# One Hymba layer step with memory attention and a PEER expert layer

A Trainium2 kernel in raw Bass, and a series of changes to it. Each change is traced through the code, then its result is given.

The kernel runs a mixing layer, memory attention and a PEER expert layer over 1,024 prompt tokens and 64 sample tokens, with one instruction stream per engine and hand-written semaphores. In the PEER part, 144 hidden blocks (16 query blocks, then 128 expert blocks) are multiplied on the tensor engine in three token groups each and moved out of PSUM by the ScalarE, and the expert blocks are stored to `hid_d`, while the Vector engine selects experts and the gates are built into `gs`. Each expert block is then loaded by `expert_in`, split into high and low parts by `expert_high` and `expert`, and multiplied in quads whose sums go into `acc`. SBUF is laid out by hand with a cursor that is set back several times, so late buffers such as `vh0`, `vh1` and `acc` lie on the bytes of earlier ones such as `gs`, `xh` and `ur`. Counting semaphores (`hidden`, `gelu`, `u_lo`, `v_hi`, `gated` and others) order each reuse behind the last reader.

## The inputs

The reference program's inputs, by name, type and shape:

~~~text
x_prompt: float32 [1, 1024, 1024]
x_sample: float32 [8, 8, 1024]
mem_prompt: float32 [1, 256, 1024]
cache_swa_k: float32 [1, 8, 128, 2, 64]
cache_swa_v: float32 [1, 8, 128, 2, 64]
cache_mem_k: float32 [1, 8, 256, 4, 128]
cache_mem_v: float32 [1, 8, 256, 4, 128]
norm_mix_g: float32 [1, 1024]
w_in: float32 [1, 1024, 1792]
ln_v_g: float32 [1, 512]
ln_v_b: float32 [1, 512]
spatial_w: float32 [1, 4, 128, 128]
spatial_b: float32 [1, 4, 128]
attn_sinks: float32 [1, 8]
rel_bias: float32 [32, 8]
norm_a_out_g: float32 [1, 512]
norm_b_out_g: float32 [1, 512]
w_out: float32 [1, 1024, 1024]
norm_mem_g: float32 [1, 1024]
norm_memsrc_g: float32 [1, 1024]
w_mq: float32 [1, 1024, 512]
w_mk: float32 [1, 1024, 512]
w_mv: float32 [1, 1024, 512]
w_mo: float32 [1, 512, 1024]
norm_ffn_g: float32 [1, 1024]
peer_wq: float32 [1, 1024, 2048]
peer_keys: float32 [1, 8, 2, 128, 128]
peer_u: float32 [1, 16384, 1024]
peer_v: float32 [1, 16384, 1024]
norm_final_g: float32 [1024]
~~~

## The kernel

This version passes the check below. Parts that the changes do not touch are left out, as marked.

~~~python
import numpy as np
import concourse.bass as bass
from concourse import mybir
from concourse.alu_op_type import AluOpType as ALU
F32 = mybir.dt.float32
F32R = mybir.dt.float32r
U32 = mybir.dt.uint32
ACT = mybir.ActivationFunctionType
AX = mybir.AxisListType
D = 1024
DC = D // 128
SEQ, DEC_B, DEC_L = 1024, 8, 8
SAMPLE = DEC_B * DEC_L
T = SEQ + SAMPLE
NT = SEQ // 128
GRP = 4
NH, NKV, HD = 8, 2, 64
MIXC = 512
KV = NKV * HD
IN_COLS = 2 * MIXC + NH * HD + 2 * KV
Q0, K0 = 2 * MIXC, 2 * MIXC + NH * HD
WIN = 128
SKEYS = WIN + DEC_L
NMEM, MH, MD = 256, 4, 128
MW = MH * MD
PH, PK, TOPK = 8, 128, 16
HK = PH * TOPK
NEG = -1e30
GONE = -3.0e38
EPS = 1e-6
BUCKETS = 32
TOEP = 384
TG = [(0, 364), (364, 364), (728, 360)]
NG = len(TG)
NQB = 2 * PH
NB = NQB + PK
SELECT0 = NQB + 2
PICK = 5
PICKED = SELECT0 + PICK * (NT + 1)
GATE0 = PICKED + 2
QUADS = T // 4
GATE1 = GATE0 + QUADS // 4
HALF = 16
QUAD = 4
TURN = GATE1 + 3
NQUAD = PK // QUAD
OGRP = 2 * (NT + 1)
O_BANKS = 6
C_ID, C_FLIP, C_TRIL, C_BD, C_IOTA, C_OH, C_MASK, C_ROW = 0, 128, 256, 384, 448, 576, 960, 1344
C_W = C_ROW + SAMPLE
def width(t):
    return SAMPLE if isinstance(t, int) and t == NT else 128
def hymba_step_kernel(nc, x, mem, kTc, vc, mkTc, mvc, swa_k_old, swa_v_old, gains, rows, final, w_in, w_out,
                      wsT, wsS, sbias, sbiasS, rel, sinks, w_mq, w_mk, w_mv, w_mo, wq, keysT, u_t, v_w,
                      consts, y, swa_kp, swa_vp, mem_k, mem_v, swa_ks, swa_vs, chunk_v):
    toep_d = nc.dram_tensor("toeplitz_rows", [NH, TOEP], F32).ap()
    x3_d = nc.dram_tensor("x_before_peer", [T, D], F32).ap()
    hid_d = nc.dram_tensor("hidden_after_gelu", [PK, 128, T], F32).ap()
    gates_d = nc.dram_tensor("gates", [QUADS // HALF, 128, PK, 4 * HALF], F32).ap()
    base0 = nc.sbuf_base
    end = nc.sbuf_usable_end
    cursor = [base0]
    def sb(name, shape, dt=F32):
        size = int(np.prod(shape[1:])) * 4
        at = (cursor[0] + 31) // 32 * 32
        cursor[0] = at + size
        assert cursor[0] <= end, (name, cursor[0] - end)
        return nc.alloc_sbuf_tensor_at(name, shape, dt, offset=at)
    cst = sb("cst", [128, C_W])
    gain = sb("gain", [128, 6, DC])
    half = sb("half", [128, 8])
    ssq = sb("ssq", [128, 16])
    rst = sb("rst", [128, 16])
    var = sb("var", [128, 16])
    zero8 = sb("zero8", [128, 8])
    ident = cst[:, C_ID:C_ID + 128]
    common = cursor[0]
    xres = sb("xres", [128, NT + 1, D])
    xn = sb("xn", [128, D])
    xT = sb("xT", [128, DC, 128])
    sq = sb("sq", [128, D])
    sink = sb("sink", [128, NH])
    ab = cursor[0]
    win = sb("win", [128, DC, IN_COLS])
    wout = sb("wout", [128, DC, D])
# ... lines 86 to 92 left out
    PT = sb("PT", [128, NH, 2, 128])
# ... lines 94 to 109 left out
    kTc_s = sb("kTc_s", [128, DEC_B, WIN])
    cursor[0] = ab
    vc_s = sb("vc_s", [128, DEC_B, KV])
    vnew = sb("vnew", [DEC_L, DEC_B, KV])
# ... lines 114 to 118 left out
    oTs = sb("oTs", [HD, 512])
    next_w = cursor[0]
    assert next_w + 2 * DC * MW * 4 <= ab + DC * IN_COLS * 4
    cursor[0] = ab
    mkT = sb("mkT", [128, MH, NMEM])
    mkv = sb("mkv", [128, 2, 2, MW])
# ... lines 125 to 127 left out
    mxb = sb("mxb", [128, 4, MH])
    assert cursor[0] <= next_w
    cursor[0] = next_w
    wmk = sb("wmk", [128, DC, MW])
    wmv = sb("wmv", [128, DC, MW])
# ... lines 133 to 138 left out
    xnc = wmk[:, 2:4, :].rearrange("p a b -> p (a b)")
    cursor[0] = common
    gs = sb("gs", [128, 2, PK, 4 * HALF])
    oneA = sb("oneA", [128, 2, 4, 128], F32R)
    plain = sb("plain", [128, 2, 4, 128])
    oneB = sb("oneB", [128, 2, 4, 2, 128], F32R)
    after_g = cursor[0]
    cursor[0] = common
    skey = sb("skey", [128, NT + 2, 2 * PH, PK])
    assert cursor[0] <= after_g
    cursor[0] = after_g
    xh = sb("xh", [128, DC, T], F32R)
    xl = sb("xl", [128, DC, T], F32R)
    after_x = cursor[0]
    ur = sb("ur", [128, 2, D])
    uh = sb("uh", [128, 2, D], F32R)
    ul = sb("ul", [128, 2, D], F32R)
    hid = sb("hid", [128, 2, T])
    at_sel = cursor[0]
    kys = sb("kys", [128, 2 * PH, PK])
    cursor[0] = at_sel
    selT = sb("selT", [128, 3, T])
    at_v16 = cursor[0]
    v16 = sb("v16", [128, 2 * PH, TOPK])
    i16 = sb("i16", [128, 2 * PH, TOPK], U32)
    top = sb("top", [128, PH, TOPK])
    pos = sb("pos", [128, PH, TOPK], U32)
    prow = sb("prow", [128, 2, HK], U32)
    i16f = sb("i16f", [128, PH, TOPK])
    sel = sb("sel", [128, 2, 3, HK])
    gsum = sb("gsum", [128, 2, PH])
    after_small = cursor[0]
    cursor[0] = at_v16
    gh = sb("gh", [128, T], F32R)
    assert cursor[0] <= after_small
    cursor[0] = common
    vr = sb("vr", [128, 2, D])
    act_in = sb("act_in", [128, 2, T])
    gate_in = sb("gate_in", [128, 2, T])
    vh0 = sb("vh0", [128, QUAD, D], F32R)
    vl0 = sb("vl0", [128, QUAD, D], F32R)
    w0a = sb("w0a", [128, 2, 2 * T], F32R)
    fgain = sb("fgain", [128, D])
    stack = sb("stack", [128, SAMPLE])
    assert cursor[0] <= after_g
    cursor[0] = after_g
    vh1 = sb("vh1", [128, QUAD, D], F32R)
    vl1 = sb("vl1", [128, QUAD, D], F32R)
    w1 = sb("w1", [128, QUAD, 2 * T], F32R)
    assert cursor[0] <= after_x
    cursor[0] = after_x
    acc = sb("acc", [128, NT + 1, D])
    w0b = sb("w0b", [128, 2, 2 * T], F32R)
    vh, vl = (vh0, vh1), (vl0, vl1)
    def wboth(par, j):
        return w1[:, j, :] if par else (w0a, w0b)[j // 2][:, j % 2, :]
    O_ORDER = [NT] + list(range(NT))
    Y_ORDER = [0, 1, 2, 3, NT, 4, 5, 6, 7]
    def slot(t):
        return (t + 1) % (NT + 1)
    cursor[0] = common
    yo = sb("yo", [128, 2, D])
    ysq = sb("ysq", [128, D])
    ps = nc.alloc_psum_tensor("ps", [128, 8, 512], F32)
    def banks(a, n):
        return ps[:, a:a + n, :].rearrange("p a b -> p (a b)")
    sems = {}
    def sem(name):
        if name not in sems:
            sems[name] = nc.alloc_semaphore(name)
        return sems[name]
    def need(e, name, value):
        if not (isinstance(value, int) and value <= 0):
            e.wait_ge(sem(name), value)
    class Chain:
        def __init__(self, e, name):
            self.e, self.name, self.base, self.k, self.off = e, name, 0, 0, 0
        def __call__(self, ins):
            self.mark(ins)
            self.wait()
        def mark(self, ins):
            ins.then_inc(sem(self.name), 1)
            self.k += 1
        def wait(self):
            self.e.wait_ge(sem(self.name), self.off + (self.base + self.k))
        def enter(self, i, start, per):
            self.base += self.k - start * per
            self.k = 0
            self.off, self.per = i * per, per
        def leave(self, end):
            assert self.k == self.per, (self.name, self.k, self.per)
            self.base += end * self.per
            self.k, self.off = 0, 0
    class Drained:
        def __init__(self, e):
            self.e = e
        def __call__(self, ins):
            self.e.drain()
        def mark(self, ins):
            pass
        def wait(self):
            self.e.drain()
    SEEN = []
    def seen(e, name):
        e.sem_inc(sem(name), 1)
        if name not in SEEN:
            SEEN.append(name)
    def wide(ap, n):
        return ap.unsqueeze(len(ap.shape)).to_broadcast([*ap.shape, n])
    CONSTS_IN = 16 * 3
    def known(t, v):
        return isinstance(t, int) and t == v
    LAST = NT
# ... lines 252 to 403 left out
    def at(ap, t):
        return ap[:, t, :] if isinstance(t, int) else ap[:, bass.ds(t, 1), :].squeeze(1)
    def x_square(e, m, src, p, col, name):
        e.drain()
        need(e, "a_rstd", m)
        nc.scalar.activation(sq[0:p, :], src, ACT.Square, accum_out=ssq[0:p, col:col + 1]).then_inc(sem(name), 1)
# ... lines 410 to 414 left out
    def a_act(e, t, n):
        p = width(t)
        if t is not None:
# ... lines 418 to 439 left out
            if sample:
                e.wait_ge(sem("a_rstd"), NT + 1)
                m_square(e, 0)
                e.wait_ge(sem("s_ot"), 1)
                nc.scalar.activation(oTs[:], ps[0:HD, 6, :], ACT.Copy).then_inc(sem("s_ot_sb"), 1)
        if n is not None:
# ... lines 446 to 461 left out
            if not known(n, 0):
                e.wait_ge(sem("a_kT"), n)
                nc.scalar.activation(kTa[:, 0:WIN], kTa[:, WIN:2 * WIN], ACT.Copy)
                e.drain()
            nc.scalar.activation(kTa[:, WIN:WIN + np_], ps[:, 5, 0:np_], ACT.Copy).then_inc(sem("a_kT"), 1)
        if t is not None and n is None:
            e.drain()
            y_squares(e, t, p)
        m = 0 if n is None and t is None else (None if n is None else n + 1)
# ... lines 471 to 476 left out
    def rsqrt_mean(ch, src, dst, mean, p, c0, c1):
        ch(nc.gpsimd.tensor_scalar(var[0:p, c0:c1], src, mean, EPS, ALU.mult, ALU.add))
        return nc.gpsimd.tensor_tensor(dst, var[0:p, c0:c1], half[0:p, 0:c1 - c0], ALU.pow)
# ... lines 480 to 501 left out
    def gained(dst, src, which, p, lo, cnt):
        return nc.vector.tensor_tensor(dst[:, lo:lo + cnt, 0:p],
                                       src.rearrange("p (c t) -> p c t", t=128)[:, lo:lo + cnt, 0:p],
                                       wide(gain[:, which, lo:lo + cnt], p), ALU.mult)
# ... lines 506 to 629 left out
    def m_turn_dve(e):
        e.wait_ge(sem("a_yt"), NT + 1)
        e.wait_ge(sem("a_out"), NT * 2)
        for k in range(2):
            gained(yT, banks(0, 2), 1, SAMPLE, k * 4, 4).then_inc(sem("a_yT"), 1)
        m_scaled(e, 1)
        m_gained(e, 1)
        for k in range(2):
            c = slice(k * 512, k * 512 + 512)
            e.wait_ge(sem("a_out"), NT * 2 + k + 1)
            nc.vector.tensor_tensor(xres[0:SAMPLE, NT, c], xres[0:SAMPLE, NT, c], ps[0:SAMPLE, 2 + k, :],
                                    ALU.add).then_inc(sem("a_xmid"), 1)
    def setup_pe(e):
        e.wait_ge(sem("const_in"), CONSTS_IN)
        nc.tensor.matmul(ps[0:NH, 4, 0:TOEP], relS[:, :], cst[0:BUCKETS, C_OH:C_OH + TOEP], start=True,
                         stop=True).then_inc(sem("toep_mm"), 1)
# ... lines 646 to 676 left out
    def s_bias_dve(e):
        e.wait_ge(sem("s_bias_mm"), 1)
        for k in range(4):
            nc.vector.tensor_copy(biasS[:, 2 * k:2 * k + 2, :],
                                  ps[0:SAMPLE, 4 + k, 0:2 * SKEYS].rearrange("p (h s) -> p h s", h=2)).then_inc(sem("s_bias"), 2)
    def memx(m):
        return PT[:, 4 * m:4 * m + 4, :, :].rearrange("p a b c -> p (a b c)")
# ... lines 684 to 700 left out
    def m_keys(e, m):
# ... lines 702 to 706 left out
        i.then_inc(sem("m_ktr"), 1)
    def m_square(e, m):
        e.wait_ge(sem(f"mem_in_{m}"), 16)
        need(e, "m_rstd", m)
        e.drain()
        nc.scalar.activation(sq[:], memx(m), ACT.Square, accum_out=ssq[:, 0:1]).then_inc(sem("m_ssq"), 1)
    def m_act(e, m):
        for k in range(2):
            e.wait_ge(sem("m_mm"), m * 2 + k + 1)
            nc.scalar.activation(mkv[:, m, k, :], ps[:, 2 + 2 * m + k, :], ACT.Copy).then_inc(sem("m_kv"), 1)
    def m_keys_act(e, m):
        e.wait_ge(sem("m_ktr"), m + 1)
        nc.scalar.activation(mkT[:, :, m * 128:(m + 1) * 128], ps[:, 4 + 3 * m, :].rearrange("p (h t) -> p h t", h=MH),
                             ACT.Copy).then_inc(sem("m_kT"), 1)
# ... lines 721 to 736 left out
    ORD = [0, NT] + list(range(1, NT))
    def b_steps():
        real = lambda i: i if 0 <= i <= NT else None
        return [(real(i - 2), real(i - 1), real(i), real(i - 4)) for i in range(NT + 3)]
# ... lines 741 to 831 left out
    def b_square(e, m):
        if m <= NT:
            mp = width(ORD[m])
            if m == 1:
                e.wait_ge(sem("a_xmid"), (NT + 1) * 2)
            need(e, "b_rstd", m)
            nc.scalar.activation(sq[0:mp, :], xres[0:mp, ORD[m], :], ACT.Square, accum_out=ssq[0:mp, 0:1]).then_inc(sem("b_xssq"), 1)
    def x_square_of(e, c):
        p = width(ORD[c])
        e.wait_ge(sem("b_xmid"), (c + 1) * 2)
        need(e, "c_rstd", c)
        e.drain()
        nc.scalar.activation(sq[0:p, :], xres[0:p, ORD[c], :], ACT.Square, accum_out=ssq[0:p, 8:9]).then_inc(sem("c_xssq"), 1)
    def x_high(e, c):
        e.wait_ge(sem("c_xf"), c + 1)
        nc.scalar.activation(xh[:, :, cols(ORD[c])], xf[:, :, 0:width(ORD[c])], ACT.Copy).then_inc(sem("xh_ready"), 1)
    def b_act(e, t, q, x, c):
# ... lines 849 to 876 left out
        if x is not None:
            e.drain()
            b_square(e, x + 2)
        if t == NT:
# ... lines 881 to 888 left out
    def x_pool(e, ch, c):
# ... lines 890 to 892 left out
        rsqrt_mean(ch, ssq[0:p, 8:9], rst[0:p, 8:9], 1.0 / D, p, 8, 9).then_inc(sem("c_rstd"), 1)
    def b_scaled(e, x):
        if x <= NT:
            px = width(ORD[x])
            e.wait_ge(sem("b_rstd"), x + 1)
            need(e, "b_tx", x)
            nc.vector.tensor_scalar(xn[0:px, :], xres[0:px, ORD[x], :], rst[0:px, 0:1], None, ALU.mult).then_inc(sem("b_xn"), 1)
# ... lines 900 to 918 left out
    def b_dve(e, ch, t, q, x, c):
        if c is not None:
            x_gained(e, c, 0)
        if t is not None:
            p = width(ORD[t])
            e.wait_ge(sem("b_pt"), t + 1)
            need(e, "b_pv", t)
            nc.vector.tensor_copy(PTb[:, 0:2, :, 0:p].rearrange("p a b c -> p (a b) c"),
                                  ps[:, 6, :].rearrange("p (a c) -> p a c", c=128)[:, :, 0:p]).then_inc(sem("b_ptV"), 1)
        if c is not None:
            x_low(e, c)
        if t is not None and t >= 1:
            x_scaled(e, t - 1)
        if x is not None:
            e.wait_ge(sem("b_tx"), x + 1)
            if x == 0:
                e.wait_ge(sem("m_mm"), 4)
            need(e, "b_qmm", x)
            for k in range(2):
                gained(xT, banks(0, 2), 2, width(ORD[x]), k * 4, 4).then_inc(sem("b_xT"), 1)
            b_scaled(e, x + 1)
        if t is not None:
            e.wait_ge(sem("b_pv"), t + 1)
            nc.vector.tensor_copy(oTb[:, :, 0:p], ps[:, 3, :].rearrange("p (h t) -> p h t", h=MH)[:, :, 0:p]).then_inc(sem("b_oT"), 1)
        if q is not None:
            pq = width(ORD[q])
            e.wait_ge(sem("b_s"), q + 1)
            ch(nc.vector.tensor_reduce(mxb[0:pq, 0, :], banks(4, 2)[0:pq, :].rearrange("p (h s) -> p h s", h=MH), AX.X, ALU.max))
            nc.vector.tensor_scalar(mxb[0:pq, 1, :], mxb[0:pq, 0, :], -1.0, None, ALU.mult).then_inc(sem("b_stat"), 1)
            e.wait_ge(sem("b_exp"), (q + 1) * MH)
            ch(nc.vector.reciprocal(mxb[0:pq, 3, :], mxb[0:pq, 2, :]))
            nc.vector.tensor_tensor(Pm[0:pq, :, :], Pm[0:pq, :, :], wide(mxb[0:pq, 3, :], NMEM), ALU.mult).then_inc(sem("b_p"), 1)
        if t == NT:
            x_gained(e, NT - 1, 0)
            x_low(e, NT - 1)
        if t is not None:
            for k in range(2):
                c_ = slice(k * 512, k * 512 + 512)
                e.wait_ge(sem("b_out"), t * 2 + k + 1)
                nc.vector.tensor_tensor(xres[0:p, ORD[t], c_], xres[0:p, ORD[t], c_], ps[0:p, 6 + k, :], ALU.add).then_inc(sem("b_xmid"), 1)
        if t == NT:
            x_scaled(e, NT)
            x_gained(e, NT, 6)
            x_low(e, NT)
    def cols(t):
        return slice(t * 128, t * 128 + width(t))
    def h_bank(g, k):
        return (g * NG + k) % 4
# ... lines 967 to 1017 left out
    def h_pe(e):
# ... lines 1019 to 1034 left out
        def gating(t, blocks):
            for j in range(blocks):
                hidden_block(e, GATE0 + t * 8 + j, GATE0 + j, t * 32 + j * 4)
# ... lines 1038 to 1040 left out
        gating(NT, 4)
        for g in range(GATE1, NB):
            hidden_block(e, g, g)
    def split_high(e, g):
# ... lines 1045 to 1047 left out
    def quad_gates(n, part):
        return ps[:, 4 + 2 * (n % 2):6 + 2 * (n % 2), :].rearrange("p b (t s j) -> p s j (b t)", t=2, s=2)[:, part, :, :]
    def kept(n):
        s = n % HALF * 4
        return gs[:, n // HALF % 2, :, s:s + 4]
# ... lines 1053 to 1058 left out
    def operand_high(e, n):
        e.wait_ge(sem("c_plain"), n + 1)
        need(e, "c_g", n - 1)
        for k in range(4):
            tok = slice(4 * n + k, 4 * n + k + 1)
            i = nc.scalar.activation(oneB[:, n % 2, k, 0, :], plain[:, n % 2, k, :], ACT.Copy, scale=gh[:, tok].bitcast(F32))
        i.then_inc(sem("c_high"), 1)
# ... lines 1066 to 1072 left out
    def operand_next(e, n):
        if n + 2 < QUADS:
            operand_high(e, n + 2)
    def gates_out(e, hf):
        e.wait_ge(sem("c_free"), (hf + 1) * HALF)
        e.dma_start(gates_d[hf], gs[:, hf % 2, :, :]).then_inc(sem(f"gates_out_{hf % 2}"), 16)
    def h_act(e):
        e.sem_inc(sem("c_selT_turn"), 1)
        for g in range(NB):
            for k, (o, w) in enumerate(TG):
                e.wait_ge(sem("hidden"), g * NG + k + 1)
                if k == 0 and g >= 2:
                    if g - 2 < NQB:
                        e.wait_ge(sem("keys_mm"), (g - 1) * 3)
                    else:
                        e.wait_ge(sem(f"hid_out_{g % 2}"), (g - NQB) // 2 * 16)
                if GATE0 <= g < GATE1:
                    gates_high(e, (g - GATE0) * 4 + k)
                    operand_next(e, (g - GATE0) * 4 + k)
                nc.scalar.activation(hid[:, g % 2, o:o + w], ps[:, h_bank(g, k), 0:w],
                                     ACT.Copy if g < NQB else ACT.Gelu_apprx_tanh).then_inc(sem("gelu"), 1)
                if k == 0 and GATE0 + 4 <= g <= GATE1 and (g - GATE0) % 4 == 0:
                    gates_out(e, (g - GATE0) // 4 - 1)
            if g + 2 < NB:
                split_high(e, g + 2)
            if GATE0 <= g < GATE1:
                gates_high(e, (g - GATE0) * 4 + 3)
                operand_next(e, (g - GATE0) * 4 + 3)
            t, j = divmod(g - SELECT0, PICK)
            if 0 <= t <= NT and j == 3:
                p = width(t)
                e.wait_ge(sem("c_cen"), t + 1)
                nc.scalar.activation(sel[0:p, t % 2, 2, :], sel[0:p, t % 2, 2, :], ACT.Exp).then_inc(sem("c_exp"), 1)
            if 1 <= t <= NT and j == PICK - 1:
                picks_kept(e, t - 1)
            if g == PICKED:
                picks_kept(e, NT)
                nc.scalar.activation(gh[:], selT[:, 2, :], ACT.Copy).then_inc(sem("gh_ready"), 1)
            if g == PICKED + 1:
                operand_high(e, 0)
                operand_high(e, 1)
            if TURN < g <= TURN + QUAD:
                expert_high(e, g - TURN - 1)
    def split_low(e, g):
        e.wait_ge(sem("u_hi"), g + 1)
        nc.gpsimd.tensor_tensor(ul[:, g % 2, :], ur[:, g % 2, :], uh[:, g % 2, :].bitcast(F32), ALU.subtract).then_inc(sem("u_lo"), 1)
    def h_pool(e):
        for g in range(2, NB):
            split_low(e, g)
    def top16(ch, out16, idx16, vals, cnt):
        for k in range(cnt):
            nc.vector.max(out16[:, k, 0:8], vals[:, k, :])
        ch.wait()
        for k in range(cnt):
            nc.vector.max_index(idx16[:, k, 0:8], out16[:, k, 0:8], vals[:, k, :])
        ch.wait()
        for k in range(cnt):
            nc.vector.match_replace(out=vals[:, k, :], in_to_replace=out16[:, k, 0:8], in_values=vals[:, k, :], imm_value=GONE)
        ch.wait()
        for k in range(cnt):
            nc.vector.max(out16[:, k, 8:16], vals[:, k, :])
        ch.wait()
        for k in range(cnt):
            nc.vector.max_index(idx16[:, k, 8:16], out16[:, k, 8:16], vals[:, k, :])
        ch.wait()
    def picks(e, ch, t, between):
        p = width(t)
        own = skey[0:p, t + 1, :, :]
        flat = own.rearrange("p c n -> p (c n)")
        spare = skey[0:p, t, :, :].rearrange("p c n -> p (c n)")
        cand = flat.rearrange("p (h n) -> p h n", h=PH)
        top16(ch, v16[0:p], i16[0:p], own, 2 * PH)
        between()
        v16v = v16[0:p, :, :].rearrange("p (h s) k -> p h s k", s=2)
        i16v = i16[0:p, :, :].rearrange("p (h s) k -> p h s k", s=2)
        ch(nc.vector.tensor_tensor(flat.rearrange("p (h a b) -> p h a b", h=PH, a=TOPK), wide(v16v[:, :, 0, :], TOPK),
                                   v16v[:, :, 1, :].unsqueeze(2).to_broadcast([p, PH, TOPK, TOPK]), ALU.add))
        top16(ch, top[0:p], pos[0:p], cand, PH)
        need(e, "c_selt", t - 1)
        g2 = sel[0:p, t % 2, 2, :].rearrange("p (h k) -> p h k", h=PH)
        nc.vector.tensor_tensor(g2, top[0:p, :, :], top[0:p, :, 0:1].to_broadcast([p, PH, TOPK]), ALU.subtract).then_inc(sem("c_cen"), 1)
# ... lines 1154 to 1172 left out
    def h_dve(e, ch):
        e.wait_ge(sem("x3_out"), (NT + 1) * 16)
        for n in range(3 * NQB):
            c, q = divmod(n, 3)
            e.wait_ge(sem("keys_mm"), n + 1)
            if q < 2:
                nc.vector.tensor_copy(skey[:, 1 + 4 * q:5 + 4 * q, c, :],
                                      ps[:, 4 + n % 4, :].rearrange("p (t k) -> p t k", t=4)).then_inc(sem("keys_sb"), 1)
            else:
                nc.vector.tensor_copy(skey[0:SAMPLE, NT + 1, c, :], ps[0:SAMPLE, 4 + n % 4, 0:128]).then_inc(sem("keys_sb"), 1)
        e.wait_ge(sem("keys_sb"), 3 * NQB)
        for t in range(NT + 1):
            picks(e, ch, t, (lambda: softmaxed(e, ch, t - 1)) if t else (lambda: None))
        softmaxed(e, ch, NT)
        e.wait_ge(sem("c_selT"), NT + 1)
        e.wait_ge(sem("gh_ready"), 1)
        ch(nc.vector.tensor_tensor(selT[:, 2, :], selT[:, 2, :], gh[:].bitcast(F32), ALU.subtract))
        iota = cst[:, C_IOTA:C_IOTA + 128]
        def operands(n):
            need(e, "c_g", n - 1)
            tok = slice(4 * n, 4 * n + 4)
            if n >= 2:
                e.wait_ge(sem("c_high"), n - 1)
            nc.vector.tensor_tensor(plain[:, n % 2, :, :], iota.unsqueeze(1).to_broadcast([128, 4, 128]),
                                    wide(selT[:, 1, tok], 128), ALU.is_equal).then_inc(sem("c_plain"), 1)
            nc.vector.tensor_tensor(oneA[:, n % 2, :, :], iota.unsqueeze(1).to_broadcast([128, 4, 128]),
                                    wide(selT[:, 0, tok], 128), ALU.is_equal)
            e.wait_ge(sem("c_plain"), n + 1)
            nc.vector.tensor_tensor(oneB[:, n % 2, :, 1, :], plain[:, n % 2, :, :], wide(selT[:, 2, tok], 128),
                                    ALU.mult).then_inc(sem("c_low"), 1)
        def gates_low(n):
            e.wait_ge(sem("c_ghi"), n + 1)
            nc.vector.tensor_tensor(kept(n), kept(n), quad_gates(n, 1), ALU.add).then_inc(sem("c_free"), 1)
        operands(0)
        operands(1)
        for n in range(QUADS):
            if n + 2 < QUADS:
                operands(n + 2)
            gates_low(n)
    def output_quad(e, qd, par):
        e.wait_ge(sem("v_lo"), (qd + 1) * QUAD)
        e.wait_ge(sem("w_lo"), (qd + 1) * QUAD)
        for k in range(OGRP):
            t, h = O_ORDER[k // 2], k % 2
            if known(qd, 0) and k < O_BANKS:
                if k == 0:
                    e.wait_ge(sem("gelu"), NB * NG)
            else:
                e.wait_ge(sem("added"), qd * OGRP + k - O_BANKS + 1)
            c = slice(h * 512, (h + 1) * 512)
            if t == NT:
                parts = [(wboth(par, b)[:, SEQ:SEQ + 2 * SAMPLE], v_[par][:, b, c]) for b in range(QUAD) for v_ in (vh, vl)]
            else:
                low = T + SAMPLE + t * 128
                parts = [(wboth(par, b)[:, o:o + 128], v_[par][:, b, c])
                         for b in range(QUAD) for o, v_ in ((t * 128, vh), (low, vh), (t * 128, vl))]
            mm_sum(ps[:, k % O_BANKS, :], parts, "output")
            if known(qd, NQUAD - 1) and k == 9:
                sample_summed(e)
    def sample_summed(e):
        e.wait_ge(sem("added"), (NQUAD - 1) * OGRP + 2)
        e.wait_ge(sem("stacked"), 1)
        for h in range(2):
            i = nc.tensor.matmul(ps[0:SAMPLE, 6 + h, :], stack[:, :], acc[:, slot(NT), h * 512:(h + 1) * 512], start=True, stop=True)
        i.then_inc(sem("s_sum"), 1)
    def o_pe(e):
        output_quad(e, 0, 0)
        output_quad(e, 1, 1)
        with e.Fori(2, NQUAD - 2, 2) as qd:
            output_quad(e, qd, 0)
            output_quad(e, qd + 1, 1)
        output_quad(e, NQUAD - 2, 0)
        output_quad(e, NQUAD - 1, 1)
    def expert_high(e, b):
        qd, j = divmod(b, QUAD)
        par = qd % 2
        e.wait_ge(sem(f"v_in_{b % 2}"), (b // 2 + 1) * 16)
        if b == 0:
            e.wait_ge(sem("c_g"), QUADS)
        if qd == 1 and j == 0:
            e.wait_ge(sem("hidden"), NB * NG)
        if qd >= 2:
            e.wait_ge(sem("output"), (qd - 1) * OGRP)
        nc.scalar.activation(vh[par][:, j, :], vr[:, b % 2, :], ACT.Copy).then_inc(sem("v_hi"), 1)
        e.wait_ge(sem("gated"), b + 1)
        nc.scalar.activation(wboth(par, j)[:, 0:T], act_in[:, b % 2, :], ACT.Copy).then_inc(sem("w_hi"), 1)
    def o_act(e):
        for b in range(QUAD, PK):
            expert_high(e, b)
        for i, t in enumerate(Y_ORDER):
            p = width(t)
            if t == NT:
                e.wait_ge(sem("s_whole"), 2)
            else:
                e.wait_ge(sem("added"), (NQUAD - 1) * OGRP + 2 * t + 4)
            need(e, "y_rstd", i)
            if i == 0:
                e.wait_ge(sem("w_lo"), PK)
            nc.scalar.activation(ysq[0:p, :], acc[0:p, slot(t), :], ACT.Square, accum_out=ssq[0:p, 0:1]).then_inc(sem("y_ssq"), 1)
    def o_pool(e, ch):
        for i, t in enumerate(Y_ORDER):
            p = width(t)
            e.wait_ge(sem("y_ssq"), i + 1)
            need(e, "y_scaled", i)
            rsqrt_mean(ch, ssq[0:p, 0:1], rst[0:p, 0:1], 1.0 / D, p, 0, 1).then_inc(sem("y_rstd"), 1)
    def expert(e, b):
        qd, j = divmod(b, QUAD)
        par = qd % 2
        e.wait_ge(sem(f"act_in_{b % 2}"), (b // 2 + 1) * 16)
        e.wait_ge(sem(f"gate_in_{b % 2}"), (b // 2 + 1) * 16)
        nc.vector.tensor_tensor(act_in[:, b % 2, :], act_in[:, b % 2, :], gate_in[:, b % 2, :], ALU.mult).then_inc(sem("gated"), 1)
        e.wait_ge(sem("v_hi"), b + 1)
        nc.vector.tensor_tensor(vl[par][:, j, :], vr[:, b % 2, :], vh[par][:, j, :].bitcast(F32), ALU.subtract).then_inc(sem("v_lo"), 1)
        e.wait_ge(sem("w_hi"), b + 1)
        w = wboth(par, j)
        nc.vector.tensor_tensor(w[:, T:T + SAMPLE], act_in[:, b % 2, SEQ:T], w[:, SEQ:T].bitcast(F32), ALU.subtract)
        nc.vector.tensor_tensor(w[:, T + SAMPLE:2 * T], act_in[:, b % 2, 0:SEQ], w[:, 0:SEQ].bitcast(F32), ALU.subtract).then_inc(sem("w_lo"), 1)
    def summed(e, qd, k):
        t, h = O_ORDER[k // 2], k % 2
        c = slice(h * 512, h * 512 + 512)
        e.wait_ge(sem("output"), qd * OGRP + k + 1)
        if qd == 0 and k in (0, 4, 12):
            part = (0, 4, 12).index(k)
            e.wait_ge(sem(f"acc_in_{part}"), 32 if part == 0 else 16)
        nc.vector.tensor_tensor(acc[:, slot(t), c], acc[:, slot(t), c], ps[:, k % O_BANKS, :], ALU.add).then_inc(sem("added"), 1)
    def scaled_out(e, i):
        t = Y_ORDER[i]
# ... lines 1300 to 1307 left out
    def o_dve(e):
        e.wait_ge(sem("c_g"), QUADS)
        for b in range(QUAD):
            expert(e, b)
        e.wait_ge(sem("u_lo"), NB)
        nc.vector.memset(acc[SAMPLE:128, slot(NT), :], 0.0)
        nc.vector.tensor_tensor(stack[:, :], ident[:, 0:SAMPLE], ident[:, SAMPLE:128], ALU.add).then_inc(sem("stacked"), 1)
        e.wait_ge(sem("stacked"), 1)
        cuts = (0, 4, 9, 13, OGRP)
        for qd in range(NQUAD - 1):
            for j in range(QUAD):
                expert(e, (qd + 1) * QUAD + j)
                for k in range(cuts[j], cuts[j + 1]):
                    summed(e, qd, k)
# ... lines 1322 to 1334 left out
    with nc.Block() as block:
        @block.gpsimd
        def _(pool):
            ch = Chain(pool, "pool_step")
            pool.wait_ge(sem("half_ready"), 1)
            a_pool(pool, ch, None, None)
            a_pool(pool, ch, None, 0)
            a_pool(pool, ch, 0, 1)
            with pool.Fori(1, NT - 2) as t:
                ch.enter(t, 1, 3)
                a_pool(pool, ch, t, t + 1)
                ch.leave(NT - 2)
            a_pool(pool, ch, NT - 2, NT - 1)
            a_pool(pool, ch, NT - 1, NT)
            a_pool(pool, ch, NT, None)
            m_pool(pool, ch, 1)
            pool.wait_ge(sem("m_xn"), 2)
            b_pool(pool, ch, 0)
            b_pool(pool, ch, 1)
            for t, q, x, c in b_steps():
                if t is not None and t >= 1:
                    x_pool(pool, ch, t - 1)
                if x is not None and x + 2 <= NT:
                    b_pool(pool, ch, x + 2)
            pool.wait_ge(sem("b_qmm"), NT + 1)
            split_low(pool, 0)
            x_pool(pool, ch, NT)
            split_low(pool, 1)
            h_pool(pool)
            o_pool(pool, ch)
        @block.scalar
        def _(act):
            a_act(act, None, None)
            a_act(act, None, 0)
            a_act(act, 0, 1)
            with act.Fori(1, NT - 2) as t:
                a_act(act, t, t + 1)
            a_act(act, NT - 2, NT - 1)
            a_act(act, NT - 1, NT)
            a_act(act, NT, None)
            m_square(act, 1)
            m_act(act, 0)
            m_keys_act(act, 0)
            act.wait_ge(sem("m_rstd"), 2)
            b_square(act, 0)
            m_act(act, 1)
            m_keys_act(act, 1)
            b_square(act, 1)
            for t, q, x, c in b_steps():
                b_act(act, t, q, x, c)
            h_act(act)
            o_act(act)
        @block.vector
        def _(dve):
            ch = Drained(dve)
            setup_dve(dve)
            a_dve(dve, ch, None, 0)
            ws_dve(dve)
            a_dve(dve, ch, 0, 1)
            with dve.Fori(1, NT - 2) as t:
                a_dve(dve, ch, t, t + 1)
            a_dve(dve, ch, NT - 2, NT - 1)
            a_dve(dve, ch, NT - 1, NT)
            s_bias_dve(dve)
            a_dve(dve, ch, NT, None)
            m_turn_dve(dve)
            b_scaled(dve, 0)
            for t, q, x, c in b_steps():
                b_dve(dve, ch, t, q, x, c)
            h_dve(dve, ch)
            o_dve(dve)
        @block.tensor
        def _(pe):
            setup_pe(pe)
            a_pe(pe, None, 0)
            a_pe(pe, 0, 1)
            with pe.Fori(1, NT - 1) as t:
                a_pe(pe, t, t + 1)
            a_pe(pe, NT - 1, NT)
            s_bias_pe(pe)
            a_pe(pe, NT, None)
            m_turn(pe)
            for t, q, x, c in b_steps():
                b_pe(pe, t, q, x, c)
            h_pe(pe)
            o_pe(pe)
        @block.sync
        def _(sp):
            def load(dst, src, name):
                sp.dma_start(dst, src).then_inc(sem(name), 16)
            load(xres[:, 0, :], x[0:128, :], "x_in_0")
            load(cst[:], consts, "const_in")
            load(relS[:], rel, "const_in")
            load(gain[:], gains, "const_in")
            load(win[:, :, 0:512], w_in[:, :, 0:512], "w_in_0")
            load(sink[:], sinks.partition_broadcast(128), "rows_in")
            load(lnrow[:], rows[0:2, :].partition_broadcast(128), "rows_in")
            load(sbs[:], sbias, "rows_in")
            load(sbsS[:], sbiasS, "rows_in")
            load(win[:, :, 512:1024], w_in[:, :, 512:1024], "w_in_1")
            sp.wait_ge(sem("toep_sb"), 1)
            load(toep_d, toepS, "toep_moved")
            sp.wait_ge(sem("toep_moved"), 16)
            load(hank[:], bass.AP(toep_d.tensor, 0, [[1, 128], [TOEP, NH], [1, 2 * WIN]]), "toep_moved")
            load(win[:, :, 1024:IN_COLS], w_in[:, :, 1024:IN_COLS], "w_in_2")
            load(wsTs[:], wsT, "tokens_ws_in")
# ... lines 1441 to 1474 left out
            def block_in(g):
                if g >= 2:
                    sp.wait_ge(sem("u_lo"), g - 1)
                if g < NQB:
                    load(ur[:, g % 2, :].rearrange("p (c k) -> p c k", c=DC), wq[:, :, g * 128:(g + 1) * 128], f"u_in_{g % 2}")
                else:
                    load(ur[:, g % 2, :], u_t[:, g - NQB, :], f"u_in_{g % 2}")
            for i, t in enumerate(ORD):
                sp.wait_ge(sem("b_xmid"), (i + 1) * 2)
                load(x3_d[t * 128:t * 128 + width(t), :], xres[0:width(t), t, :], "x3_out")
                if t == NT:
                    sp.wait_ge(sem("b_pv"), i + 1)
                    block_in(0)
                    block_in(1)
            sp.wait_ge(sem("mem_out"), 32)
            load(kys[:], keysT, "keys_in")
            def expert_in(b):
                if b == 0:
                    halves = QUADS // HALF
                    sp.wait_ge(sem("c_g"), QUADS)
                    sp.wait_ge(sem("gates_out_0"), (halves + 1) // 2 * 16)
                    sp.wait_ge(sem("gates_out_1"), halves // 2 * 16)
                if b >= 2:
                    sp.wait_ge(sem("v_lo"), b - 1)
                load(vr[:, b % 2, :], v_w[:, b, :], f"v_in_{b % 2}")
                if b < 2:
                    sp.wait_ge(sem(f"hid_out_{b}"), 16)
                else:
                    sp.wait_ge(sem("w_lo"), b - 1)
                load(act_in[:, b % 2, :], hid_d[b], f"act_in_{b % 2}")
                if b >= 2:
                    sp.wait_ge(sem("gated"), b - 1)
                load(gate_in[:, b % 2, :].rearrange("p (h t) -> p h t", t=4 * HALF), gates_d[:, :, b, :].rearrange("h p t -> p h t"), f"gate_in_{b % 2}")
            for g in range(NB):
                if g + 2 < NB:
                    block_in(g + 2)
                if g >= NQB:
                    sp.wait_ge(sem("gelu"), (g + 1) * NG)
                    load(hid_d[g - NQB], hid[:, g % 2, :], f"hid_out_{g % 2}")
                if TURN <= g < TURN + QUAD:
                    expert_in(g - TURN)
            def acc_in(t, n, part):
                load(acc[:, slot(t):slot(t) + n, :], x3_d[t * 128:(t + n) * 128, :].rearrange("(t p) d -> p t d", p=128), f"acc_in_{part}")
            sp.wait_ge(sem("u_lo"), NB)
            load(acc[0:SAMPLE, slot(NT), :], x3_d[SEQ:T, :], "acc_in_0")
            acc_in(0, 1, 0)
            sp.wait_ge(sem("hidden"), NB * NG)
            acc_in(1, 4, 1)
            load(fgain[:], final.partition_broadcast(128), "final_gain_in")
            for k in range(2):
                sp.wait_ge(sem(f"hid_out_{k}"), PK // 2 * 16)
            acc_in(5, NT - 5, 2)
            for b in range(QUAD, PK):
                expert_in(b)
            for i, t in enumerate(Y_ORDER):
                sp.wait_ge(sem("y_scaled"), i + 1)
                load(y[t * 128:t * 128 + width(t), :], yo[0:width(t), i % 2, :], f"y_out_{i % 2}")
            sp.wait_ge(sem("y_out_0"), (NT // 2 + 1) * 16)
            sp.wait_ge(sem("y_out_1"), NT // 2 * 16)
            for name in SEEN:
                sp.wait_ge(sem(name), 3 * (NT + 1))
def bucket_constants():
    c = np.zeros((128, C_W), np.float32)
    i = np.arange(128)
    c[:, C_ID:C_ID + 128] = np.eye(128)
    c[:, C_FLIP:C_FLIP + 128] = np.eye(128)[::-1]
    c[:, C_TRIL:C_TRIL + 128] = i[:, None] <= i[None, :]
    s = np.arange(SAMPLE)
    c[:SAMPLE, C_BD:C_BD + SAMPLE] = (s[:, None] // DEC_L == s[None, :] // DEC_L) & (s[:, None] <= s[None, :])
    c[:, C_IOTA:C_IOTA + 128] = i
    exact = BUCKETS // 2
    for m in range(TOEP):
        d = 2 * WIN - 1 - m
        if 0 <= d < WIN:
            large = exact + int(np.float32(np.log(np.float32(max(d, 1)) / np.float32(exact)))
                                / np.float32(np.log(WIN / exact)) * np.float32(BUCKETS - exact))
            c[d if d < exact else min(large, BUCKETS - 1), C_OH + m] = 1.0
        else:
            c[:NH, C_MASK + m] = NEG
    c[:DEC_L, C_ROW:C_ROW + SAMPLE] = np.arange(DEC_L)[:, None] == s[None, :] % DEC_L
    return c
def chunked(w):
    return np.ascontiguousarray(w.reshape(-1, 128, w.shape[-1]).transpose(1, 0, 2))
def by_chunk(v):
    return v.reshape(-1, 128).T
def laid_out(inp):
    a = {k: np.asarray(v) for k, v in inp.items()}
    l0 = {k: v[0] for k, v in a.items()}
    w = a["w_in"][0]
    q = w[:, Q0:K0].reshape(D, NKV, 4, HD).transpose(0, 2, 1, 3).reshape(D, NH * HD)
    gains = np.zeros((128, 6, DC), np.float32)
    gains[:, 0] = by_chunk(l0["norm_mix_g"])
# ... lines 1567 to 1572 left out
    return dict(
# ... lines 1574 to 1581 left out
        wsT=wsT, wsS=np.tile(wsT[:DEC_L, :, :DEC_L], (DEC_B, 1, DEC_B)),
        sbias=l0["spatial_b"].T, sbiasS=np.tile(l0["spatial_b"].T[:DEC_L], (DEC_B, 1)),
        rel=a["rel_bias"], sinks=a["attn_sinks"].reshape(1, NH),
        w_mq=chunked(l0["w_mq"]), w_mk=chunked(l0["w_mk"]), w_mv=chunked(l0["w_mv"]), w_mo=chunked(l0["w_mo"]),
        wq=chunked(l0["peer_wq"]), keysT=l0["peer_keys"].reshape(2 * PH, PK, 128).transpose(2, 0, 1),
        u_t=l0["peer_u"].reshape(PK, PK, DC, 128).transpose(3, 1, 2, 0).reshape(128, PK, D),
        v_w=l0["peer_v"].reshape(PK, PK, D), consts=bucket_constants())
OUTS = dict(y=(T, D), swa_kp=(WIN, KV), swa_vp=(WIN, KV), mem_k=(NMEM, MW), mem_v=(NMEM, MW),
            swa_ks=(DEC_B, WIN, KV), swa_vs=(DEC_B, WIN, KV), chunk_v=(SAMPLE, MIXC))
def kernel(**inputs):
# ... lines 1592 to 1595 left out
    args = {k: nc.dram_tensor(k, v.shape, mybir.dt.from_np(v.dtype), kind="ExternalInput").ap() for k, v in arrays.items()}
    outs = {k: nc.dram_tensor("out_" + k, s, F32, kind="ExternalOutput").ap() for k, s in OUTS.items()}
# ... lines 1598 to 1606 left out
~~~

## The check

Each version is built for the chip and then run in the instruction-level simulator with its race detector on. The run must end, and the outputs must be finite and agree with the reference within bounds. A version can fail by a data race (a PSUM bank conflict among them), a semaphore race, a deadlock, NaN or inf, wrong values, a read of memory that it has not written, or a refusal by the build. The simulator fills memory that was never written with NaN and refuses most reads of bytes that still belong to an earlier tile.

## Change 1, to the kernel above

~~~diff
--- before.py
+++ after.py
@@ -42,7 +42,7 @@
 GATE1 = GATE0 + QUADS // 4
 HALF = 16
 QUAD = 4
-TURN = GATE1 + 3
+TURN = NB - QUAD
 NQUAD = PK // QUAD
 OGRP = 2 * (NT + 1)
 O_BANKS = 6
~~~

The change sets `TURN` to `NB - QUAD`, moving the first `expert_in` and `expert_high` calls to the last iterations of the hidden loops. Two things are to be checked: whether `h_act` and `o_act` together call `expert_high` exactly once for every block, and whether the waits of `expert_in(0)` to `expert_in(3)` in the sync loop can be met where they now stand.

`NB` is 144 and `QUAD` is 4, so `TURN` becomes 140. In `h_act`, `if TURN < g <= TURN + QUAD:` spans g = 141 to 144, but `for g in range(NB):` ends at 143, which gives blocks 0, 1 and 2. `o_act` starts at `range(QUAD, PK)`, block 4. Block 3 gets no call, so `vh0[:, 3, :]` has no writer before block 11.

The sync loop calls `expert_in` at g = 140 to 143, blocks 0 to 3. The last `gates_out` was issued at g = 133. Blocks 2 and 3 wait for `v_lo` of 1 and 2, which follow `expert_high` of blocks 0 and 1 at g = 141 and 142. These waits are met.

On the Vector engine, `expert` of block 3 waits for `v_hi` ≥ 4. The fourth increment comes from block 4, which fills `vh1[:, 0, :]` and whose load needs `v_lo` ≥ 3, which block 2 gives. The subtraction then reads `vh0[:, 3, :]`, floats 9,472 to 10,495 past `common`, which still belong to `gs` (floats 0 to 16,383). The later wait `w_hi` ≥ 4 is a second fault, since block 4 needs `gated` ≥ 5 first, but the read precedes it.

Verdict: it reads memory that it has not written, or goes out of bounds.

Result: the version read memory that it had not written, or went out of bounds.

~~~text
RuntimeError: Attempt to read data for sbuf tensor vh0_132 (id: 89) accessed memory that's potentially conflicting with
  - gs_107 (line 68, 
~~~

## Change 2, to the kernel above

~~~diff
--- before.py
+++ after.py
@@ -42,7 +42,7 @@
 GATE1 = GATE0 + QUADS // 4
 HALF = 16
 QUAD = 4
-TURN = GATE1 + 3
+TURN = NB - QUAD
 NQUAD = PK // QUAD
 OGRP = 2 * (NT + 1)
 O_BANKS = 6
@@ -186,7 +186,6 @@
     vl1 = sb("vl1", [128, QUAD, D], F32R)
     w1 = sb("w1", [128, QUAD, 2 * T], F32R)
     assert cursor[0] <= after_x
-    cursor[0] = after_x
     acc = sb("acc", [128, NT + 1, D])
     w0b = sb("w0b", [128, 2, 2 * T], F32R)
     vh, vl = (vh0, vh1), (vl0, vl1)
@@ -1111,7 +1110,7 @@
             if g == PICKED + 1:
                 operand_high(e, 0)
                 operand_high(e, 1)
-            if TURN < g <= TURN + QUAD:
+            if g > TURN:
                 expert_high(e, g - TURN - 1)
     def split_low(e, g):
         e.wait_ge(sem("u_hi"), g + 1)
@@ -1257,7 +1256,7 @@
         e.wait_ge(sem("gated"), b + 1)
         nc.scalar.activation(wboth(par, j)[:, 0:T], act_in[:, b % 2, :], ACT.Copy).then_inc(sem("w_hi"), 1)
     def o_act(e):
-        for b in range(QUAD, PK):
+        for b in range(NB - TURN - 1, PK):
             expert_high(e, b)
         for i, t in enumerate(Y_ORDER):
             p = width(t)
@@ -1511,7 +1510,7 @@
                 if g >= NQB:
                     sp.wait_ge(sem("gelu"), (g + 1) * NG)
                     load(hid_d[g - NQB], hid[:, g % 2, :], f"hid_out_{g % 2}")
-                if TURN <= g < TURN + QUAD:
+                if g >= TURN:
                     expert_in(g - TURN)
             def acc_in(t, n, part):
                 load(acc[:, slot(t):slot(t) + n, :], x3_d[t * 128:(t + n) * 128, :].rearrange("(t p) d -> p t d", p=128), f"acc_in_{part}")
~~~

The change sets `TURN` to `NB - QUAD`, places `acc` and `w0b` directly behind `w1`, and rewrites the bounds of the `expert_high` and `expert_in` loops. Two things are to be checked: whether the `o_dve` memset and `acc_in_0` loads follow the last matmul reading `xl`, and whether `h_act` and `o_act` together run `expert_high` once per block, in order.

`acc` starts 16,896 floats past `after_g` and `xl` ends at 17,408, so `acc[:, 0, 0:512]`, slot 0 being `slot(NT)`, covers `xl[:, 7, 576:1088]`. The sync engine loads slot 0 after `gelu` ≥ 432, hence after `hidden` reached 432. The memset follows `expert` of block 3, which waits for `v_hi` ≥ 4. `h_act` supplies three, so the fourth comes from `o_act`, queued behind the ScalarE's wait for `hidden` ≥ 432. Matmuls complete in program order (the Trainium skill, "TensorE: Matmul & The Clock Gate"), so that count covers every read of `xl`. The rest of slot 0 and slot 1 lie on `ur`, which `u_lo` ≥ 144 frees; slots 2 to 5 end inside `ul` and are loaded after `hidden` ≥ 432, and slots 6 to 8, which reach past `hid`, after the last `hid_out` counts. `w0b` begins 384 floats past `hid`.

`TURN` is 140. `if g > TURN:` holds for g = 141, 142 and 143, blocks 0, 1 and 2, and `range(NB - TURN - 1, PK)` runs 3 to 127: 128 calls in ascending order. `expert_in` runs for blocks 0 to 3 at g = 140 to 143, then from `QUAD`. Block 3's load needs `v_lo`, `w_lo` and `gated` of 2, which block 1 has given once its `expert_high` at g = 142 and its `expert` are through. Every block is split once, with its load present.

Verdict: it passes the check.

Result: the version passed the check.

## Change 3, to the kernel above

~~~diff
--- before.py
+++ after.py
@@ -1111,7 +1111,7 @@
             if g == PICKED + 1:
                 operand_high(e, 0)
                 operand_high(e, 1)
-            if TURN < g <= TURN + QUAD:
+            if g > TURN:
                 expert_high(e, g - TURN - 1)
     def split_low(e, g):
         e.wait_ge(sem("u_hi"), g + 1)
~~~

The change drops the upper bound on `g` in the condition under which `h_act` calls `expert_high`. Two things are to be checked: whether every `v_in` and `hidden` wait in those calls can be met while `h_act` still has `gelu` increments to give, and whether each block passes through `expert_high` exactly once across `h_act` and `o_act`.

`TURN` is 136, so `if g > TURN:` calls `expert_high` for blocks 0 to 6 at g = 137 to 143. At g = 141 the block is 4, whose first wait is `v_in_0` ≥ 48. The sync loop calls `expert_in` only for g = 136 to 139, so blocks 0 and 2 have brought `v_in_0` to 32. Block 4's load stands in `for b in range(QUAD, PK):`, behind the whole g loop. At its wait the ScalarE has given 142 × 3 = 426 `gelu` increments.

The sync engine, at g = 142, waits for `gelu` ≥ 429. The ScalarE gives that only after g = 141 ends, and g = 141 ends only after block 4 is loaded. The circle is closed. The tensor engine stops too: `h_bank` has four banks, so hidden group 430 takes the bank of group 426 and needs the 427th `gelu`. The next wait in the call, `hidden` ≥ 432, could not be met either.

Blocks pass through `expert_high` at 0 to 6 in `h_act` and at 4 to 127 in `o_act`, so blocks 4, 5 and 6 would run twice. This second fault is not reached, because the ScalarE never leaves g = 141.

Verdict: it deadlocks.

Result: the version deadlocked.

~~~text
DeadlockException: Deadlock detected!
simulate(): machine quiescent with 42 timeline(s) still parked — deadlock:
  core 0 I-20858: parked on DeviceAcquire { device: Engine { engine: PE, component: WAIT_STAGE }, role: OTHER, parts: DeviceParts { mask: 65535, mode: 0 } }
  core 0 I-20858: parked on SemWait { wait: SyncWait { sync_type: semaphore, id: 169, ant_name: Some("gelu"), wait_mode: sem_ge_imm, wait_value: Some(427), wait_reg: None }, receive_overhead_ns: 29 }
  core 0 I-20859: parked on DeviceAcquire { device: Engine { engine: PE, component: WAIT_STAGE }, role: OTHER, parts: DeviceParts { mask: 65535, mode: 0 } }
  core 0 I-20860: parked on DeviceAcquire { device: Engine { engine: PE, component: WAIT_STAGE }, role: OTHER, parts: DeviceParts { mask: 65535, mode: 0 } }
[cut]
~~~
